# A change to a kernel

A Trainium2 kernel in raw Bass. Each change is traced through the code before it is run; then its result is given, and at the end why.

## The inputs

From the reference program:

~~~python
D_MODEL = 1024
BATCH = 1
SEQ = 256
DEPTH = 1
DA_HEADS = 8
DA_HEAD_DIM = 64
DA_V_DIM = 2 * DA_HEAD_DIM
DA_QK_W = DA_HEADS * 2 * DA_HEAD_DIM
DA_V_W = DA_HEADS * DA_V_DIM
Q_BLOCK = 128
DIL_PAIRS = ((128, 1), (512, 4), (2048, 16))
DIL_HEADS_PER_GROUP = 4
DIL_HEADS = DIL_HEADS_PER_GROUP * len(DIL_PAIRS)
DIL_HEAD_DIM = 64
DIL_W = DIL_HEADS * DIL_HEAD_DIM
DIL_OUT_W = DIL_HEADS_PER_GROUP * DIL_HEAD_DIM
N_BRANCH = 2
IN_COLS = 2 * DA_QK_W + DA_V_W + 3 * DIL_W + N_BRANCH * D_MODEL
ROPE_THETA = 500000.0
ROT_DIM = 16
D_FF = 2816
EPS = 1e-6
NEG = -1e30
N_META = 16
D_HY = 512
HY_GROUPS = 8
HY_SHORT = 3
HY_EMB = 33
HY_BANDS = (HY_EMB - 1) // 2
HY_FFN = 64
HY_TARGET = 1e-2
HY_DECAY_HI = 0.3
HY_DECAY_LO = 1.5
D_RG = 1024
RG_HEADS = 8
RG_HEAD_DIM = D_RG // RG_HEADS
RG_CONV = 4
RG_C = 8.0
PEER_HEADS = 8
N_KEYS = 128
N_EXPERTS = N_KEYS * N_KEYS
D_KEY = 256
D_HALF = D_KEY // 2
PEER_TOPK = 16
PEER_CHUNK = 16
D_IN = 3 * D_HY + 2 * D_RG + 2 * D_MODEL
def setup_inputs(seed=0):
    out = dict(first_inputs(seed))
    for name, value in second_inputs(seed + 1).items():
        if name != "x":
            out[name + "_2"] = value
    return out
def setup_inputs(seed=0):
    import zlib
    import numpy as np
    out = dict(_drawn_inputs(seed))
    spreads = {}
    factors = {'g_final_2': 8.287,
     'g_mix_2': 2.815,
     'b_gate_2': 7.675,
     'hy_conv_b_2': 2.895,
     'hy_b1_2': 2.889,
     'hy_freq_2': 8.0,
     'rg_gate_b_2': 27.47,
     'g_ffn_2': 30.728,
     'rg_conv_b_2': 6.03}
    for name, (base, spread) in spreads.items():
        noise = np.random.default_rng([zlib.crc32(name.encode()), seed]).standard_normal(out[name].shape)
        drawn = base * np.exp(spread * noise) if base else spread * noise
        out[name] = __import__('jax').numpy.asarray(drawn.astype(out[name].dtype))
    for name, factor in factors.items():
        out[name] = (out[name] * factor).astype(out[name].dtype)
    return out
~~~

## The kernel

This version passes the check below. Parts that the changes do not touch are left out, as marked.

~~~python
import math
from contextlib import ExitStack
import numpy as np
import concourse.bass as bass
from concourse import mybir
F32 = mybir.dt.float32
F32R = mybir.dt.float32r
I32 = mybir.dt.int32
U32 = mybir.dt.uint32
BF16 = mybir.dt.bfloat16
ALU = mybir.AluOpType
ACT = mybir.ActivationFunctionType
AX = mybir.AxisListType
P = 128
D = 1024
KT = D // P
T = 256
# ... lines 18 to 21 left out
EPS = 1e-6
DA_H = 8
# ... lines 24 to 61 left out
    by, hi, lo, before, slot = [], [], [], [], []
# ... lines 63 to 107 left out
LT = [(0, P), (P, P), (2 * P, NM)]
# ... lines 109 to 118 left out
def build(nc, x_d, meta_d, pos_d, stream_d, cols_d, w1_d, w2_d, w3_d, zt_d, decay_d, dft_d, idft_d, mask_d, sq_d, keys_d, out_d):
    with ExitStack() as ctx:
# ... lines 121 to 134 left out
        ident, swap, ones = square[:, 0, :], square[:, 1, :], square[:, 2, :]
# ... lines 136 to 138 left out
        sub_root_t, sub_rstd_t = stat[:, 0, 16:32], stat[:, 1, 16:32]
# ... lines 140 to 156 left out
        ps = ctx.enter_context(nc.psum_tensor("ps", [P, 8, 512], F32))
# ... lines 158 to 208 left out
        first = s.at
# ... lines 210 to 228 left out
        s = Space(arena, first + 4 * T)
        oa = s.take(DA_H, T)
        s.take(DA_H, T)
        merged = s.take(KT, T)
# ... lines 233 to 277 left out
        chunk_done = sem("chunk_done")
# ... lines 279 to 305 left out
        qk_ready = sem("qk_ready")
        va_copied, vd_copied, gate_copied = sem("va_copied"), sem("vd_copied"), sem("gate_copied")
        da_scores, da_nbias, da_exp, da_mixed = sem("da_scores"), sem("da_nbias"), sem("da_exp"), sem("da_mixed")
        da_turned, da_tcopied, da_out, ot_ready = sem("da_turned"), sem("da_tcopied"), sem("da_out"), sem("ot_ready")
        dl_scores, dl_nbias, dl_exp, dl_prob = sem("dl_scores"), sem("dl_nbias"), sem("dl_exp"), sem("dl_prob")
        dl_turned, dl_tcopied, dl_out, od_ready = sem("dl_turned"), sem("dl_tcopied"), sem("dl_out"), sem("od_ready")
        sub_sq, sub_sum, sub_var, sub_std, oa_ready = sem("sub_sq"), sem("sub_sum"), sem("sub_var"), sem("sub_std"), sem("oa_ready")
        sg_ready, merged_ready = sem("sg_ready"), sem("merged_ready")
        rg_tap, hy_tap, rg_sig, ix_ready = sem("rg_tap"), sem("hy_tap"), sem("rg_sig"), sem("ix_ready")
        rgg_copied, gg_gelu, gl_sig, rg_square = sem("rgg_copied"), sem("gg_gelu"), sem("gl_sig"), sem("rg_square")
        hy_conv, rg_conv, vx_ready = sem("hy_conv"), sem("rg_conv"), sem("vx_ready")
        vt_turned, vt_ready, spec_ready, ys_ready = sem("vt_turned"), sem("vt_ready"), sem("spec_ready"), sem("ys_ready")
        conv_out, hy_ready = sem("conv_out"), sem("hy_ready")
        rg_gated, rg_tanh, rg_den, rg_sqrt, rg_ready, decay_ready = (
            sem("rg_gated"), sem("rg_tanh"), sem("rg_den"), sem("rg_sqrt"), sem("rg_ready"), sem("decay_ready"))
        merged2_ready = sem("merged2_ready")
        lam_e, sp_ready, rg_rate = sem("lam_e"), sem("sp_ready"), sem("rg_rate")
        pq_copied, sc_out, sc_copied = sem("pq_copied"), sem("sc_out"), sem("sc_copied")
        cv_ready, ce_ready, ew_ready, ew_turned, ewt_ready = (
            sem("cv_ready"), sem("ce_ready"), sem("ew_ready"), sem("ew_turned"), sem("ewt_ready"))
        sel_ready, g_token, g_copied, g_gated, late_gated = sem("sel_ready"), sem("g_token"), sem("g_copied"), sem("g_gated"), sem("late_gated")
        gelu_ready, peer_act = sem("gelu_ready"), sem("peer_act")
        xt_turned, xt_ready, xt_added = sem("xt_turned"), sem("xt_ready"), sem("xt_added")
        half_out, part_out = sem("half_out"), sem("part_out")
        tok_summed, tok_std, tok_rstd = sem("tok_summed"), sem("tok_std"), sem("tok_rstd")
        tok_scaled, tok_scaled_act, tok_turned, out_act, out_dve = sem("tok_scaled"), sem("tok_scaled_act"), sem("tok_turned"), sem("out_act"), sem("out_dve")
        stored = sem("stored")
# ... lines 333 to 343 stand in the diff
        def ffn_up(base, j):
            return base + (1 if j == 0 else 3 * j)
        def ffn_down(base, j):
            return base + (3 * FT - 1 if j == FT - 1 else 3 * j + 4)
        def hi_part(c):
            if c >= START["experts"]:
                return peer_hi[:, SLOT[c], :]
            if SLOT[c] >= 2 * NW:
                return low_hi[:, SLOT[c] - 2 * NW, :]
            return main_hi[:, SLOT[c], :] if SLOT[c] < NW else more_hi[:, SLOT[c] - NW, :]
        def qk_bank(n):
            return ps[:, (4, 5, 2, 3, 0, 1)[n] if n < 6 else (4, 5, 3, 0)[(n - 6) % 4], :]
        def mix_bank(n):
            return ps[:, 4 + n % 4, 0:T]
        def in2_bank(n):
            return ps[:, (4, 5, 2, 3, 0, 1)[n % 6], :]
        def side_bank(n):
            return ps[:, (6, 7, 4, 5)[n % 4], :]
        def wq_bank(n):
            return ps[:, (1, 3)[n] if n < 2 else 4 + n % 2, :]
        def squares_at(n):
            return squared if n in (0, 2, 4) else sq
        def running(n, w):
            return squares_at(n)[:, 0, 0:w] if n in (2, 4, 6) else ps[:, 6, 512 - L:512 - L + w]
        def later(n, i, step):
            return i * step + n if step else n
        def expert_u(e):
# ... lines 371 to 433 left out
        def _(pool):
# ... lines 435 to 445 left out
            def ffn(base, first):
                for r in range(first, 4):
# ... lines 448 to 453 left out
            nc.gpsimd.memset(eps_half, 4.0 * EPS).then_inc(eps_set, 1)
            pool.wait_ge(eps_set, 1)
            nc.gpsimd.memset(eps_full, EPS).then_inc(eps_set, 1)
# ... lines 457 to 506 left out
        def _(act_e):
# ... lines 508 to 516 left out
            def root(n, w, half=False):
                act_e.wait_ge(ssq_ready, sums_before(n) + 1)
                for p, c in token_tiles(w):
                    ins = A(root_t[0:p, c], ps[0:p, 6, c], ACT.Sqrt, scale=(4.0 if half else 1.0) / D, bias=(eps_half if half else eps_full)[0:p, :])
                ins.then_inc(std_ready, 1)
            def sqrt_table():
                A(spare, eps_full, ACT.Sqrt)
# ... lines 524 to 526 left out
            def token_roots(f, base):
                def summed(n, src, into):
                    A(squares_tok[:, n, :], src, ACT.Square, accum_out=into).then_inc(tok_summed, 1)
                    if n:
                        act_e.wait_ge(tok_summed, 3 * f + n + 1)
                        act_e.wait_ge(part_ready, 2 * f + n)
                        A(root_t[:, n - 1:n], into, ACT.Sqrt, scale=4.0 / D, bias=sums_of[:, n - 1, 2:3]).then_inc(tok_std, 1)
# ... lines 534 to 557 left out
            sqrt_table()
# ... lines 559 to 626 left out
            sqrt_table()
# ... lines 628 to 660 left out
                    for q in range(2):
                        A(da_p[:, hd % 2, 2 * c + q, :], ps[:, 2 * (hd % 2) + c, q * T:(q + 1) * T], ACT.Exp,
                          bias=small[:, 48 + 8 * (hd % 2) + 2 * c + q:49 + 8 * (hd % 2) + 2 * c + q],
                          accum_out=small[:, 80 + 8 * (hd % 2) + 2 * c + q:81 + 8 * (hd % 2) + 2 * c + q]).then_inc(da_exp, 1)
            da_exps(0)
            for hd in range(DA_H):
                if hd + 1 < DA_H:
                    da_exps(hd + 1)
                hi_to(START["gates"] + hd + 3)
                act_e.wait_ge(da_turned, hd + 1)
                if hd >= 2:
                    act_e.wait_ge(da_out, hd - 1)
                A(da_at[:, hd % 2, :], ps[:, 6, :], ACT.Copy).then_inc(da_tcopied, 1)
            def dl_exps(j):
                act_e.wait_ge(dl_nbias, 2 * (j + 1))
                o = 98 + 10 * (j % 2)
                for q in range(2):
                    A(dl_p[j % 2][:, :, q, :], dl_p[j % 2][:, :, q, :], ACT.Exp, bias=small[:, o + q:o + 1 + q],
                      accum_out=small[:, o + 6 + q:o + 7 + q]).then_inc(dl_exp, 1)
            def dl_copy(j):
                act_e.wait_ge(dl_turned, j + 1)
                if j >= 2:
                    act_e.wait_ge(dl_out, j // 2)
                A(dl_pt[j % 2][:, :, :, :].rearrange("p a b c -> p a (b c)"), ps[:, 3 * (j % 2):3 * (j % 2) + 3, :], ACT.Copy).then_inc(dl_tcopied, 1)
            act_e.wait_ge(da_out, DA_H)
            A(ot[:, DA_H - 1, :], ps[:, 7, 0:T], ACT.Copy).then_inc(ot_ready, 1)
            for pair in range(DIL_H // 2):
# ... lines 688 to 693 stand in the diff
                if pair == 0:
                    act_e.wait_ge(dl_scores, 2)
                    for hd in range(DA_H):
                        act_e.wait_ge(ot_ready, hd + 1)
# ... lines 698 to 705 stand in the diff
            hi_to(START["proj_a"] + 2)
            act_e.wait_ge(gate_copied, 13)
            A(sg[:, 0:13, :], sg[:, 0:13, :], ACT.Sigmoid).then_inc(sg_ready, 1)
            act_e.wait_ge(gate_copied, 2 * KT)
            A(sg[:, 13:16, :], sg[:, 13:16, :], ACT.Sigmoid).then_inc(sg_ready, 1)
            for n in range(KT):
                hi_to(START["proj_a"] + n + 3)
                act_e.wait_ge(merged_ready, n + 1)
                A(merged_parts[:, 0, n, :], mix_bank(n), ACT.Copy).then_inc(merged_hi, 1)
            for n in range(KT):
                hi_to(START["out1"] + n + 4)
                if n == KT - 2:
                    sqrt_table()
                act_e.wait_ge(chunk_done, START["out1"] + n + 1)
                squared_in(3, n, out1_bank(n))
                if n == KT - 1:
                    root(3, T)
                A(h[:, n, 0:T], out1_bank(n), ACT.Copy, scale=col("g_post_mix", n)).then_inc(gy_ready, 1)
            for k in range(KT):
                act_e.wait_ge(x_ready, KT + k + 1)
                scaled_hi(4, k, "g_pre_ffn2")
            hi_to(START["ffn2"] + 4)
            root(4, T)
            ffn(1, START["ffn2"])
            sqrt_table()
            hi_to(START["rgx"] + 2)
# ... lines 732 to 787 left out
            for d in range(2):
                act_e.wait_ge(rg_den, d + 1)
                A(m_g[d][:, :, :], m_g[d][:, :, :], ACT.Sqrt).then_inc(rg_sqrt, 1)
# ... lines 791 to 809 left out
            for k in range(KT):
                hi_to(START["out2"] + k + 3)
                if k == KT - 1:
                    sqrt_table()
# ... lines 814 to 890 left out
            sqrt_table()
# ... lines 892 to 900 left out
            for n, (t, b) in enumerate(((0, 0), (0, 1), (1, 1))):
                act_e.wait_ge(xt_added, (1, 2, 4)[n])
                A(sq_out[:, n, :], x_tok[:, t, b * 512:(b + 1) * 512], ACT.Square, accum_out=sum_t[:, t, b:b + 1]).then_inc(tok_summed, 1)
                if n:
                    act_e.wait_ge(tok_summed, 6 + n + 1)
                    act_e.wait_ge(part_out, t + 1)
                    A(root_t[:, t:t + 1], sum_t[:, t, 1:2], ACT.Sqrt, scale=1.0 / D, bias=sum_t[:, t, 2:3]).then_inc(tok_std, 1)
# ... lines 908 to 911 left out
        def _(dve):
# ... lines 913 to 961 left out
            def residual_by_token(f, base, name):
# ... lines 963 to 966 left out
                V.tensor_scalar(sums_of[:, 0, 2:3], sums_of[:, 0, 0:1], 4.0 / D, 4.0 * EPS, ALU.mult, ALU.add).then_inc(part_ready, 1)
# ... lines 968 to 970 left out
                V.tensor_scalar(sums_of[:, 1, 2:3], sums_of[:, 1, 0:1], 4.0 / D, 4.0 * EPS, ALU.mult, ALU.add).then_inc(part_ready, 1)
# ... lines 972 to 1040 left out
            def ffn(f, base):
                def one(n, done, buf):
# ... lines 1043 to 1045 left out
                    V.tensor_tensor(both, both, rstd_out[:, 0:T].unsqueeze(1).to_broadcast([P, 2, T]), ALU.mult).then_inc(scaled, 1)
# ... lines 1047 to 1084 left out
            def between(n):
                if n in (7, 10, 13):
                    m = (n - 7) // 3
                    tn = LT[m][1]
# ... lines 1089 to 1148 left out
            def gate_scale(n):
                dve.wait_ge(chunk_done, START["gates"] + n + 1)
                V.tensor_tensor(sg[:, n, :], gate_bank(n), rstd_out[:, 0:T], ALU.mult).then_inc(gate_copied, 1)
# ... lines 1152 to 1168 left out
            for hd in range(DA_H):
# ... lines 1170 to 1174 left out
                gate_scale(hd)
# ... lines 1176 to 1178 left out
                dve.wait_ge(dl_scores, j // 2 + 1)
                if j >= 2:
                    dve.wait_ge(dl_turned, j - 1)
                p, o = dl_p[j % 2], 98 + 10 * (j % 2)
                for g in range(3):
                    link(V.tensor_tensor(p[:, g, :, :], ps[:, 3 * (j % 2) + g, :].rearrange("p (q k) -> p q k", q=2), mask[:, g, :, :], ALU.add))
                for q in range(2):
                    V.tensor_reduce(small[:, o + q:o + 1 + q], p[:, :, q, :], AX.XY, ALU.max, negate=True).then_inc(dl_nbias, 1)
            def dl_probs(j):
                dve.wait_ge(dl_exp, 2 * (j + 1))
                p, o = dl_p[j % 2], 98 + 10 * (j % 2)
                link(V.reciprocal(small[:, o + 8:o + 10], small[:, o + 6:o + 8]))
                for q in range(2):
                    V.tensor_scalar(p[:, :, q, :], p[:, :, q, :], small[:, o + 8 + q:o + 9 + q], None, ALU.mult).then_inc(dl_prob, 1)
            def dl_take(pair):
                dve.wait_ge(dl_out, pair + 1)
                V.tensor_copy(odt[:, pair, :], ps[:, 7, 0:T]).then_inc(od_ready, 1)
            dl_max(0)
            gate_scale(DA_H)
            dl_max(1)
            gate_scale(DA_H + 1)
            dl_probs(0)
            dl_probs(1)
            gate_scale(DA_H + 2)
            gate_scale(DA_H + 3)
            gate_scale(DA_H + 4)
            dl_max(2)
            dl_max(3)
            dl_probs(2)
            dl_probs(3)
# ... lines 1209 to 1220 stand in the diff
                dve.wait_ge(oa_hi, hd + 1)
                low_part(oa_parts, oa, hd).then_inc(oa_lo, 1)
            gate_scale(15)
            dve.wait_ge(sg_ready, 2)
            dve.wait_ge(chunk_done, START["proj_a"])
            def merged_low(n):
                dve.wait_ge(merged_hi, n + 1)
                V.tensor_tensor(merged_parts[:, 1, n, :], mix_bank(n), merged_parts[:, 0, n, :].bitcast(F32), ALU.subtract).then_inc(merged_lo, 1)
            for n in range(KT):
                link(V.tensor_tensor(merged[:, n, :], acc(n), sg[:, 8 + n, :], ALU.mult))
            for n in range(KT):
                dve.wait_ge(chunk_done, START["proj_a"] + n + 1)
                link(V.tensor_tensor(mix_bank(n), mix_bank(n), sg[:, n, :], ALU.mult))
                V.tensor_tensor(mix_bank(n), merged[:, n, :], mix_bank(n), ALU.add).then_inc(merged_ready, 1)
                if n:
                    merged_low(n - 1)
            merged_low(KT - 1)
            add_squares(3)
            residual(3)
            add_squares(4, lambda k: scaled_lo(2, k - 3, "g_pre_ffn2") if k >= 3 else None)
            for k in range(KT - 3, KT):
                scaled_lo(2, k, "g_pre_ffn2")
            lo(START["ffn2"] + 4)
            keep_rstd(4)
            ffn(1, START["ffn2"])
            residual_by_token(1, START["ffn2"], "g_post_ffn2")
# ... lines 1247 to 1290 left out
            def rate(d):
# ... lines 1292 to 1294 left out
                V.tensor_tensor(r_g[d][:, :, :], r_g[d][:, :, :], small[:, 160 + 8 * d:168 + 8 * d].unsqueeze(2).to_broadcast([P, RT, tokens]), ALU.mult).then_inc(rg_rate, 1)
# ... lines 1296 to 1436 left out
            for t in range(2):
                link(V.tensor_copy(tif[:, t, :, :], tiu[:, t, :, :]))
                pair = tv[:, t, :, :].rearrange("p (h c) k -> p h c k", c=2)
                for i0, i1, js, at in ROWS:
                    ins = V.tensor_tensor(cand[:, t, :, at:at + (i1 - i0) * js].rearrange("p h (i j) -> p h i j", j=js),
                                          pair[:, :, 0, i0:i1].unsqueeze(3).to_broadcast([P, PH, i1 - i0, js]),
                                          pair[:, :, 1, 0:js].unsqueeze(2).to_broadcast([P, PH, i1 - i0, js]), ALU.add)
# ... lines 1444 to 1446 left out
                V.tensor_tensor(ew[:, 2, t, :].rearrange("p (h k) -> p h k", k=TOPK), cv[:, t, :, :],
                                cv[:, t, :, 0:1].to_broadcast([P, PH, TOPK]), ALU.subtract).then_inc(cv_ready, 1)
# ... lines 1449 to 1451 left out
            link(V.tensor_copy(every.rearrange("p i k h -> p i (k h)"), io16.unsqueeze(2).to_broadcast([P, TOPK, PH * TOPK])))
# ... lines 1453 to 1466 left out
            for t in range(2):
                keyf = tif[:, t, :, :].rearrange("p (h c) k -> p c k h", c=2)
                link(V.tensor_copy(key_b[:, t, :].rearrange("p (c k h) -> p c k h", c=2, k=TOPK), keyf))
                for c in range(2):
                    spot = spot_b[:, c, t, :].rearrange("p (k h) -> p k h", h=PH)
                    key = key_b[:, t, :].rearrange("p (c k h) -> p c k h", c=2, k=TOPK)[:, c, :, :]
                    link(V.tensor_tensor(hot, spot.unsqueeze(1).to_broadcast([P, TOPK, TOPK, PH]), every, ALU.is_equal))
                    link(V.tensor_tensor(hot, hot, key.unsqueeze(2).to_broadcast([P, TOPK, TOPK, PH]), ALU.mult))
# ... lines 1475 to 1481 left out
            V.tensor_tensor(wts, wts, small[:, 208:224].unsqueeze(2).to_broadcast([P, 2 * PH, TOPK]), ALU.mult).then_inc(ew_ready, 1)
# ... lines 1483 to 1492 left out
            def of_pair(tokens, n, wide):
                return tokens[:, 8 * n:8 * n + 8].unsqueeze(2).to_broadcast([P, 8, wide])
            def tables(n):
                V.tensor_tensor(place_hot[n % 2], iota[:, 0:16].unsqueeze(1).to_broadcast([P, 8, 16]), of_pair(first_place, n, 16), ALU.is_equal)
                link(V.tensor_tensor(row_hot, iota[:, 0:8].unsqueeze(1).to_broadcast([P, 8, 8]), of_pair(first_row, n, 8), ALU.is_equal))
                link(V.tensor_tensor(row_weight[n % 2], row_hot, of_pair(weight, n, 8), ALU.mult))
            def select(q):
# ... lines 1500 to 1503 left out
                V.tensor_tensor(second, iota.unsqueeze(1).to_broadcast([P, 4, NK]), second_key[:, 4 * q:4 * q + 4].unsqueeze(2).to_broadcast([P, 4, NK]), ALU.is_equal)
                hot = place_hot[q // 2 % 2][:, t, :].unsqueeze(2).to_broadcast([P, 4, 8, 16])
                row = row_weight[q // 2 % 2][:, t, :].unsqueeze(3).to_broadcast([P, 4, 8, 16])
# ... lines 1507 to 1591 left out
            def part_of(t, b):
                V.tensor_scalar(sum_t[:, t, 2:3], sum_t[:, t, b:b + 1], 1.0 / D, EPS, ALU.mult, ALU.add).then_inc(part_out, 1)
# ... lines 1594 to 1626 left out
        def _(pe):
            M = nc.tensor.matmul
            def land(c):
                pe.wait_ge(landed[c % NS], 16 * (c // NS + 1))
            def tile_whole(c, out, rhs, nk, slot_cols):
                land(c)
                for k in range(nk):
                    ins = M(out, ring[:, c % NS, slot_cols + k * P:slot_cols + (k + 1) * P], rhs(k), start=(k == 0), stop=(k == nk - 1))
                return ins
            def low(c, i=0, step=0):
                pe.wait_ge(lo_pool if BY[c] == "pool" else lo_dve, later(LO[c], i, step))
            def product(out, c, cols_at, parts, start, stop):
                w_hi, w_lo = hi_part(c)[:, cols_at:cols_at + P], ring_lo[:, c % NS, cols_at:cols_at + P]
                M(out, w_hi, parts[0], start=start, stop=False, skip_group_check=True)
                M(out, w_hi, parts[1], start=False, stop=False, skip_group_check=True)
                return M(out, w_lo, parts[0], start=False, stop=stop, skip_group_check=True)
            def tile(c, out, parts, ready=None, beside=None):
                low(c)
                for k in range(KT):
                    if ready:
                        pe.wait_ge(ready[0], ready[1] + k + 1)
                    ins = product(out, c, k * P, parts(k), k == 0, k == KT - 1)
                    if beside:
                        if k == KT - 1:
                            ins.then_inc(chunk_done, 1)
                        beside(k)
                return ins
            def h_real(k):
                return h_parts[0][:, k, NM:L], h_parts[1][:, k, NM:L]
# ... lines 1656 to 1662 stand in the diff
                pe.wait_ge(sq_added, added_before(n) + KT - 1 - (n in LAST_APART))
                for t, (t0, tn) in enumerate(LT[0:2] if w == T else LT):
                    ins = M(ps[0:tn, 6, t:t + 1], squares_at(n)[:, 0, t0:t0 + tn], ones[:, 0:1], start=(t == 0), stop=n not in LAST_APART, skip_group_check=True)
                if n in LAST_APART:
                    pe.wait_ge(sq_ready, KT * (sums_before(n) + 1))
                    for t, (t0, tn) in enumerate(LT[0:2]):
                        ins = M(ps[0:tn, 6, t:t + 1], squares_at(n)[:, KT - 1, t0:t0 + tn], ones[:, 0:1], start=False, stop=True, skip_group_check=True)
                ins.then_inc(ssq_ready, 1)
            def spread_rstd(n, w=T):
                pe.wait_ge(rstd_ready, sums_before(n) + 1)
                for t, (t0, tn) in enumerate(LT[0:2] if w == T else LT):
                    ins = spread(ps[:, 7, t0:t0 + tn], rstd_t[0:tn, t:t + 1], tn)
                ins.then_inc(rstd_spread, 1)
            def warm_up(n, bank=6):
                for _ in range(n):
                    M(ps[:, bank, T:T + P], ident, ident, start=True, stop=True)
            def opening(first, outs, begins, parts, hi_sem, lo_sem, seen, n=None, late=(0, 0, 0, 0), w=T, sum_at=None, spread_at=None, spread_low=KT - 1):
                for step in range(KT + max(late)):
                    if step < KT:
                        pe.wait_ge(hi_sem, seen + step + 1)
                    for m, out in enumerate(outs):
                        c, k = first + m, step - late[m]
                        if not 0 <= k < KT:
                            continue
                        if k == 0:
                            low(c)
                        M(out, hi_part(c)[:, k * P:(k + 1) * P], parts(k)[0], start=(k == 0 and begins[m]), stop=False, skip_group_check=True)
                        M(out, ring_lo[:, c % NS, k * P:(k + 1) * P], parts(k)[0], start=False, stop=False, skip_group_check=True)
# ... lines 1691 to 1696 left out
                for pair in range(0, len(outs), 2):
                    for k in range(KT):
                        pe.wait_ge(lo_sem, seen + k + 1)
                        for m in (pair, pair + 1):
                            ins = M(outs[m], hi_part(first + m)[:, k * P:(k + 1) * P], parts(k)[1], start=False, stop=(k == KT - 1), skip_group_check=True)
                            if k == KT - 1:
                                ins.then_inc(chunk_done, 1)
                        if n is not None and pair == 0 and spread_at is None and k == spread_low:
                            spread_rstd(n, w)
            pe.wait_ge(warm_set, 1)
            for _ in range(13):
                M(ps[:, 7, 0:T], warm[:, 0:P], warm, start=True, stop=True)
            def ffn(f, base):
# ... lines 1710 to 1725 left out
                def first(j, buf, i=0, step=0):
                    half(j, buf, 0, i, step)
                    half(j, buf, 1, i, step)
                def second(j, buf, begin, end, i=0, step=0):
                    c = ffn_down(base, j)
                    low(c, i, step)
                    for t in range(2):
                        a_hi, a_lo = (part[:, buf, t * P:(t + 1) * P] for part in ffn_act)
                        for b in range(2):
                            w_hi, w_lo = (part[:, b * 512:(b + 1) * 512] for part in (hi_part(c), ring_lo[:, c % NS, :]))
                            M(by_token(t, b), a_hi, w_hi, start=begin, stop=False)
                            M(by_token(t, b), a_hi, w_lo, start=False, stop=False)
                            ins = M(by_token(t, b), a_lo, w_hi, start=False, stop=end)
# ... lines 1739 to 1741 left out
                def turn(m, i=0, step=0):
                    pe.wait_ge(act_ready, i * 2 + (f * FT + m - 1) if step else f * FT + m - 1)
                    first(m, m % 2, i, 2 * step)
# ... lines 1745 to 1756 left out
                if f == 0:
# ... lines 1758 to 1761 left out
                    M(ps[0:FW, 7, 0:L], w1[0:2 * HB + 1, :], zt[0:2 * HB + 1, :], start=True, stop=True).then_inc(flt_pe, 1)
# ... lines 1763 to 1765 left out
                    M(ps[0:FW, 7, 0:L], w2[0:FW, :], hdn[0:FW, :], start=True, stop=True).then_inc(flt_pe, 1)
# ... lines 1767 to 1774 left out
            def turn_back(f):
                for n, (t, b) in enumerate(((0, 0), (1, 0), (0, 1), (1, 1))):
                    pe.wait_ge(*((y_scaled, 3 * f + n + 1) if n < 3 else (y_scaled_act, f + 1)))
                    for k in range(4 * b, 4 * b + 4):
                        ins = nc.tensor.transpose(turned_x(k)[:, t * P:(t + 1) * P], y_tok[:, t, k * P:(k + 1) * P], ident)
# ... lines 1780 to 1783 left out
            def between(n):
# ... lines 1785 to 1787 left out
                if n in (8, 11, 14):
                    m = (n - 8) // 3
                    t0, tn = LT[m]
# ... lines 1791 to 1794 left out
                    for d in range(2):
                        where = slice(0, P) if m < 2 else end_rows(d)
                        positions = slice(m, T, 2) if m < 2 else slice(T, L)
                        ins = M(ps[where, 1 + d, :], hdn[0:FW + 1, positions], w3[0:FW + 1, d * HY:(d + 1) * HY], start=True, stop=True)
                    ins.then_inc(flt_pe, 1)
                if n in (17, 20):
# ... lines 1801 to 1803 left out
                    for odd in range(2):
                        M(ps[:, 1 + odd, :], dft[:, odd, d, 0:P], src[:, odd, :], start=True, stop=False)
                    for odd in range(2):
                        rows = end_rows(2 * odd + d)
                        ins = M(ps[:, 1 + odd, :], dft_end[rows, 0:P], src[rows, 2, :], start=False, stop=True)
                    ins.then_inc(flt_pe, 1)
                if n == 23:
                    pe.wait_ge(flt_k, 10)
                    for m in range(3):
                        for d, src in ((0, ksum), (1, kdif)):
                            rows = slice(0, P) if m < 2 else end_rows(d)
                            table = dft[:, m, d, P:FW_T] if m < 2 else dft_end[rows, P:FW_T]
                            ins = M(ps[end_rows(d), 1 + d, :], table, src[rows, m, :], start=(m == 0), stop=(m == 2))
# ... lines 1817 to 1819 left out
            M(ps[:, 1, 0:2], ones, small[:, 0:2], start=True, stop=True).then_inc(lam_sum, 1)
# ... lines 1821 to 1826 left out
                tile(START["qk"] + n, qk_bank(n)[:, 0:T], h_real).then_inc(chunk_done, 1)
                for m in range(turned, min(turned + 2, n)):
                    between(m + 1)
                    turned = m + 1
            pe.wait_ge(flt_k, 12)
            pe.wait_ge(qk_ready, 26)
            for name, width, b0 in (("va", D, 0), ("vd", 3 * DIL_H * DH, 4)):
                if b0:
                    pe.wait_ge(qk_ready, 28)
                for k in range(KT):
                    c = START[name] + k
                    low(c)
                    for t in range(2):
                        tokens = slice(NM + t * P, NM + (t + 1) * P)
                        for n in range(2):
                            w = min(512, width - 512 * n)
                            for m, (a, b) in enumerate(((0, hi_part(c)), (0, ring_lo[:, c % NS, :]), (1, hi_part(c)))):
                                ins = M(ps[:, b0 + 2 * t + n, 0:w], h_parts[a][:, k, tokens], b[:, n * 512:n * 512 + w], start=(k == 0 and m == 0), stop=(k == KT - 1 and m == 2))
                    ins.then_inc(chunk_done, 1)
            pe.wait_ge(va_copied, 4)
            def da_score(hd):
                if hd >= 2:
                    pe.wait_ge(da_exp, 4 * (hd - 1))
                for c in range(2):
                    r0 = DH * c
                    for q in range(2):
                        ins = M(ps[:, 2 * (hd % 2) + c, q * T:(q + 1) * T], qk[r0:r0 + DH, hd, q * P:(q + 1) * P], qk[r0:r0 + DH, 8 + hd, :], start=True, stop=True)
# ... lines 1854 to 1860 stand in the diff
            def da_values(hd):
                pe.wait_ge(da_tcopied, hd + 1)
                if hd:
                    pe.wait_ge(ot_ready, hd)
                for kt in range(2):
                    ins = M(ps[:, 7, 0:T], va[:, kt, hd * P:(hd + 1) * P], da_at[:, hd % 2, kt * T:(kt + 1) * T], start=(kt == 0), stop=(kt == 1))
                ins.then_inc(da_out, 1)
            da_score(0)
            for hd in range(DA_H):
                if hd + 1 < DA_H:
                    da_score(hd + 1)
                if hd == 0:
                    pe.wait_ge(vd_copied, 4)
                gate_tile(hd)
                if hd:
                    da_values(hd - 1)
                pe.wait_ge(da_mixed, 2 * (hd + 1))
                for kt in range(2):
                    for q in range(2):
                        ins = nc.tensor.transpose(ps[:, 6, kt * T + q * P:kt * T + (q + 1) * P], da_a[:, hd % 2, q, kt * P:(kt + 1) * P], ident)
                ins.then_inc(da_turned, 1)
            def dl_score(pair):
                if pair:
                    pe.wait_ge(dl_tcopied, 2 * pair)
                else:
                    pe.wait_ge(gate_copied, DA_H)
                for g in range(3):
                    for q in range(2):
                        for r in range(2):
                            r0, n = DH * r, (DIL_H * g + 2 * pair) // 2
                            ins = M(ps[:, 3 * r + g, q * T:(q + 1) * T], qk[r0:r0 + DH, 16 + n, q * P:(q + 1) * P], qk[r0:r0 + DH, 22 + n, :], start=True, stop=True)
                ins.then_inc(dl_scores, 1)
            def head_sums(hd):
                pe.wait_ge(sub_sq, hd + 1)
                if hd == 0:
# ... lines 1896 to 1904 stand in the diff
                    for kt in range(2):
                        for q in range(2):
                            ins = nc.tensor.transpose(ps[:, 3 * (j % 2) + g, kt * T + q * P:kt * T + (q + 1) * P], dl_p[j % 2][:, g, q, kt * P:(kt + 1) * P], ident)
                ins.then_inc(dl_turned, 1)
# ... lines 1909 to 1915 stand in the diff
                    for r in range(2):
                        r0, g, kt = DH * r, n // 2, n % 2
                        at = (DIL_H * g + 2 * pair + r) * DH
                        ins = M(ps[r0:r0 + DH, 7, 0:T], vd[:, kt, at:at + DH], dl_pt[r][:, g, kt, :], start=(n == 0), stop=(n == 5), skip_group_check=True)
                ins.then_inc(dl_out, 1)
            dl_score(0)
            da_values(DA_H - 1)
            gate_tile(DA_H)
            pe.wait_ge(ot_ready, DA_H)
            gate_tile(DA_H + 1)
            gate_tile(DA_H + 2)
            gate_tile(DA_H + 3)
            dl_turn(0)
            dl_turn(1)
# ... lines 1930 to 1949 stand in the diff
                ins = tile_whole(c, acc(n), lambda k: odt[:, k, :], 2, (n % 4) * 2 * P)
                if n % 4 == 3:
                    ins.then_inc(chunk_done, 1)
            for n in range(KT):
                if n >= 4:
                    pe.wait_ge(merged_lo, n - 3)
                elif n == 2:
                    pe.wait_ge(gate_copied, 16)
                tile(START["proj_a"] + n, mix_bank(n), lambda k: (oa_parts[:, 0, k, :], oa_parts[:, 1, k, :]), (oa_lo, 0) if n == 0 else None).then_inc(chunk_done, 1)
            def merged_of(k):
                return merged_parts[:, 0, k, :], merged_parts[:, 1, k, :]
            pe.wait_ge(merged_ready, 1)
            opening(START["out1"], [out1_bank(0), out1_bank(1)], (True, True), merged_of, merged_hi, merged_lo, 0)
            for n in range(2, KT):
                if n >= 4:
                    pe.wait_ge(gy_ready, n - 3)
                tile(START["out1"] + n, out1_bank(n), merged_of).then_inc(chunk_done, 1)
            warm_up(4, 5)
            sum_of(3)
            warm_up(2, 5)
            spread_rstd(3)
            warm_up(6)
            ffn(1, START["ffn2"])
            turn_back(1)
            opening(START["rgx"], [in2_bank(m)[:, 0:L] for m in range(4)], (True,) * 4, lambda k: (early_rgx[0][:, k, :], early_rgx[1][:, k, :]),
                    early_hi, early_lo, 0, 6, (0, 0, KT, KT), L, KT + 1, KT + 6)
            for n in range(4, RT):
# ... lines 1977 to 1985 left out
            for d in range(2):
                w = L if d == 0 else T
                for g in range(2):
                    c = START["rggate"] + 2 * d + g
                    land(c)
                    for t in range(RT):
# ... lines 1992 to 1998 left out
                        M(side_bank(n)[:, 0:w], ring[:, c % NS, t * P:(t + 1) * P], xc[d][:, t, :], start=True, stop=True).then_inc(rg_gated if t < RT - 1 else chunk_done, 1)
                    if d == 0 and g == 0:
                        pe.wait_ge(vx_ready, HYT)
                        for n, (t0, tn) in enumerate(LT):
                            positions = slice(n, T, 2) if n < 2 else slice(T, L)
                            for c in range(HYT):
                                ins = nc.tensor.transpose(ps[0:tn, n, c * P:(c + 1) * P], hu[:, c, positions], ident)
                            ins.then_inc(vt_turned, 1)
            def spectrum(n):
                if n == 0:
                    pe.wait_ge(vt_ready, 6)
                    for odd in range(2):
                        for d in range(2):
                            M(ps[:, 2 * odd + d, :], dft[:, odd, d, 0:P], vt(odd), start=True, stop=False)
                    for odd in range(2):
                        for d in range(2):
                            rows = end_rows(2 * odd + d)
                            ins = M(ps[:, 2 * odd + d, :], dft_end[rows, 0:P], vt(2)[rows, :], start=False, stop=True)
                else:
                    pe.wait_ge(ys_ready, 2)
                    for m in range(3):
                        for d in range(2):
                            rows = slice(0, P) if m < 2 else end_rows(d)
                            table = dft[:, m, d, P:FW_T] if m < 2 else dft_end[rows, P:FW_T]
                            ins = M(ps[end_rows(d), d, :], table, vt(m)[rows, :], start=(m == 0), stop=(m == 2))
                ins.then_inc(spec_ready, 1)
            def conv_back(c):
# ... lines 2026 to 2030 left out
                M(out.rearrange("p (a t) -> p a t", a=2), ys[0:3 * NM, 2, 0, at], idft_end[0:3 * NM, :].rearrange("p (t a) -> p a t", a=2), start=True, stop=False)
                for odd in range(2):
                    for d in range(2):
                        ins = M(out[:, odd * P:(odd + 1) * P], ys[:, odd, d, at], idft[:, d, odd:T:2], start=False, stop=(odd == 1 and d == 1))
# ... lines 2035 to 2070 left out
            warm_up(6, 5)
            sum_of(7)
            warm_up(2, 5)
            pe.wait_ge(x_ready, 32)
            spread_rstd(7)
            warm_up(4, 5)
            def key_scores(n):
# ... lines 2078 to 2083 left out
                for t in range(2):
                    ins = M(ps[:, 2 * t + g % 2, (n % 4) * P:(n % 4 + 1) * P], pq[:, n, t * P:(t + 1) * P], keys[:, n, :], start=True, stop=True)
# ... lines 2086 to 2097 left out
            def first(e, i=0, step=0):
# ... lines 2099 to 2103 left out
            def bank_product(e, c, t, b, begin, end):
                a_hi, a_lo = (part[:, e % 3, t * P:(t + 1) * P] for part in peer_part)
                w_hi, w_lo = (part[:, b * 512:(b + 1) * 512] for part in (hi_part(c), ring_lo[:, c % NS, :]))
                M(by_token(t, b), a_hi, w_hi, start=begin, stop=False)
                M(by_token(t, b), a_hi, w_lo, start=False, stop=False)
                return M(by_token(t, b), a_lo, w_hi, start=False, stop=end)
# ... lines 2110 to 2117 left out
            def turn_tokens(t):
                if t:
                    pe.wait_ge(xt_ready, 2)
                for k in range(KT):
                    ins = nc.tensor.transpose(ps[:, 6 + k // 4, k % 4 * P:(k % 4 + 1) * P], x[:, k, NM + t * P:NM + (t + 1) * P], ident)
                ins.then_inc(xt_turned, 1)
            first(0)
            first(1)
            with pe.Fori(0, N_EARLY // 6 - 1) as i:
                for m in range(2, 8):
                    pe.wait_ge(gelu_ready, i * 6 + (m - 1))
                    first(m, i, 6)
            for e in range(N_EARLY - 4, N_EARLY):
                pe.wait_ge(gelu_ready, e - 1)
                first(e)
            pe.wait_ge(ew_ready, 1)
            for n in range(3):
                for t in range(2):
                    ins = nc.tensor.transpose(ps[:, 1 + n, t * P:(t + 1) * P], ew[:, n, t, :], ident)
                ins.then_inc(ew_turned, 1)
            def four(q):
# ... lines 2139 to 2141 left out
                for m in range(4):
                    ins = M(quad_bank(q)[:, m * P:(m + 1) * P], sels[q % 2][0][:, m, :], sels[q % 2][1][:, m, :], start=True, stop=True)
                ins.then_inc(g_token, 1)
            for q in range(QUADS + 1):
                for e in range(up_to(q - 1), up_to(q)):
                    pe.wait_ge(gelu_ready, e - 1)
                    first(e)
# ... lines 2149 to 2157 left out
                    second(m, i=i, step=6, los=3)
            turn_tokens(0)
            first(NA)
            first(NA + 1)
            second(NA)
            turn_tokens(1)
            with pe.Fori(0, N_PAIRS - 1) as i:
                for m in range(2, 8):
                    pe.wait_ge(gelu_ready, i * 6 + (NA + m - 1))
                    first(NA + m, i, 6)
                    second(NA + m - 1, i=i, step=6)
            for e in range(NK - 6, NK - 1):
                pe.wait_ge(gelu_ready, e - 1)
                first(e)
                second(e - 1)
            pe.wait_ge(gelu_ready, NK - 2)
            first(NK - 1)
            def piece_of(e, t, b):
                return bank_product(e, base + expert_v(e), t, b, False, e == NK - 1)
            low(base + expert_v(NK - 2))
            pe.wait_ge(peer_act, NK - 1)
            for t, b in ((0, 0), (0, 1), (1, 0)):
                piece_of(NK - 2, t, b)
            low(base + expert_v(NK - 1))
            pe.wait_ge(peer_act, NK)
            piece_of(NK - 1, 0, 0).then_inc(y_done, 1)
            piece_of(NK - 1, 0, 1).then_inc(y_done, 1)
# ... lines 2185 to 2192 stand in the diff
                        ins = nc.tensor.transpose(turned_back(t, b, j), x_tok[:, t, k * P:(k + 1) * P], ident)
                    ins.then_inc(tok_turned, 1)
def _by_tile(w, t=P):
    k, n = w.shape
    return w.reshape(k // P, P, n // t, t).transpose(2, 1, 0, 3).reshape(n // t, P, -1)
def _by_row(w):
    return w.reshape(w.shape[0] // P, P, w.shape[1])
def _stream(i):
    def lagged(first, second):
        out = [first[0]]
        for j in range(1, len(second)):
            out += [first[j], second[j - 1][None]]
        return out + [second[-1][None]]
    def mlp(gu, down):
        up = _by_tile(gu)
        return lagged([np.stack([up[j], up[FT + j]]) for j in range(FT)], _by_row(down))
    w = i["w_in"][0]
    cuts = np.cumsum([0, D, D, D, 768, 768, 768, D, D])
    qa, ka, va, qd, kd, vd, ga, gb = (w[:, a:b] for a, b in zip(cuts[:-1], cuts[1:]))
    w2 = i["w_in_2"][0]
    cuts = np.cumsum([0, HY, HY, HY, D, D, 2 * D])
    x0, x1, v, rx, rg, gl = (w2[:, a:b] for a, b in zip(cuts[:-1], cuts[1:]))
    pad = np.zeros((D, D - 768), np.float32)
    u = i["peer_u_2"][0].reshape(NK, NK, KT, P).transpose(0, 3, 2, 1).reshape(NK, P, D)
    vv = i["peer_v_2"][0].reshape(NK, NK, D)
    parts = (
        mlp(i["w_gu1"][0], i["w_down1"][0])
# ... lines 2220 to 2254 left out
def _constants():
# ... lines 2256 to 2278 left out
    sq = np.stack([np.eye(P, dtype=f32), swap, np.ones((P, P), f32)], 1)
# ... lines 2280 to 2304 left out
~~~

## The check

Each version is built for the chip and then run in the instruction-level simulator with its race detector on. The run must end, and the outputs must be finite and agree with the reference within bounds. A version can fail by a data race, a semaphore race, a deadlock, NaN or inf, wrong values, a read of memory that it has not written, or a refusal by the build. The simulator fills memory that was never written with NaN and refuses most reads of bytes that still belong to an earlier tile. The race detector takes semaphore waits and drains, with what follows from them, as order. Queue order serves between TensorE's matmuls and transposes, except in the row-tile case below; on another engine it does not order a compute instruction's write after an earlier compute instruction's read, whatever the distance. It also counts as data races, when nothing orders them, two engines on one PSUM bank and 32-partition quadrant, reads included; two matmuls from different row tiles of one tiling mode into one bank and quadrant; and two Pool instructions in which different Q7 cores both read or both write the same 16 partitions, the cores being counted from each operand's start partition. A wait on an engine's compute instruction covers its earlier compute instructions. Most reads of SBUF or PSUM bytes last written under another tensor's name are refused, padding included.

## Change 1, to the kernel above

~~~diff
--- before.py
+++ after.py
@@ -333,11 +333,15 @@
         N_SMALL, N_CONST = 5, 18
         def acc(n):
             return ps[:, n // 2, (n % 2) * T:(n % 2 + 1) * T]
+        def head_sum(c):
+            return ps[:, 7, c:c + 1] if c < DA_H else ps[:, 6, T + c:T + c + 1]
         def token_tiles(w):
             return ((P, slice(0, 2)), (NM, slice(2, 3)))[:1 if w == T else 2]
         def rstd(w):
             return ps[:, 7, 0:w]
         def gate_bank(n):
+            if n == 14:
+                return ps[:, 7, T:2 * T]
             return ps[:, 4 + n % 2 if n < DA_H else 7 if n in (9, 11) else 6, 0:T]
         def real(buf, k):
             return buf[:, k, NM:L]
@@ -688,6 +692,10 @@
                 for j in (2 * pair, 2 * pair + 1):
                     dl_exps(j)
                     hi_to(START["gates"] + DA_H + 3 + j + pair)
+                if pair:
+                    sqrt_table()
+                    act_e.wait_ge(sub_var, 2)
+                    A(sub_root_t, sub_root_t, ACT.Sqrt).then_inc(sub_std, 1)
                 for j in (2 * pair, 2 * pair + 1):
                     hi_to(min(START["gates"] + DA_H + 5 + j + pair, START["proj_b"] - 1))
                     dl_copy(j)
@@ -698,8 +706,6 @@
                         A(merged[:, hd, :], ot[:, hd, :], ACT.Square).then_inc(sub_sq, 1)
                     act_e.wait_ge(dl_out, 1)
                     A(odt[:, 0, :], ps[:, 7, 0:T], ACT.Copy).then_inc(od_ready, 1)
-            act_e.wait_ge(sub_var, 1)
-            A(sub_root_t, sub_root_t, ACT.Sqrt).then_inc(sub_std, 1)
             for hd in range(DA_H):
                 act_e.wait_ge(oa_ready, hd + 1)
                 A(oa_parts[:, 0, hd, :], oa[:, hd, :], ACT.Copy).then_inc(oa_hi, 1)
@@ -1209,12 +1215,14 @@
             gate_scale(DA_H + 5)
             dve.wait_ge(sub_sum, 1)
             f = (1.0 - LAMBDA_INIT) ** -2
-            V.tensor_scalar(sub_root_t, ps[:, 7, 0:2 * DA_H], f / P, f * EPS, ALU.mult, ALU.add).then_inc(sub_var, 1)
+            V.tensor_scalar(sub_root_t[:, 0:DA_H], ps[:, 7, 0:DA_H], f / P, f * EPS, ALU.mult, ALU.add).then_inc(sub_var, 1)
+            V.tensor_scalar(sub_root_t[:, DA_H:2 * DA_H], ps[:, 6, T + DA_H:T + 2 * DA_H], f / P, f * EPS, ALU.mult, ALU.add).then_inc(sub_var, 1)
             dve.wait_ge(sub_std, 1)
             V.reciprocal(sub_rstd_t, sub_root_t).then_inc(sub_rstd, 1)
             gate_scale(14)
-            dl_take(1)
             for hd in range(DA_H):
+                if hd == DA_H - 1:
+                    dl_take(1)
                 dve.wait_ge(sub_spread, hd // 2 + 1)
                 V.scalar_tensor_tensor(oa[:, hd, :], ot[:, hd, :], col("g_subln"), acc(hd), ALU.mult, ALU.mult).then_inc(oa_ready, 1)
             for hd in range(DA_H):
@@ -1656,7 +1664,7 @@
             def h_all(k):
                 return h_parts[0][:, k, :], h_parts[1][:, k, :]
             def spread(out, column, tn):
-                return M(out, column.to_broadcast([tn, P]), ident[0:tn, 0:tn], start=True, stop=True)
+                return nc.tensor.transpose(out, column.to_broadcast([tn, P]), ident[0:tn, 0:tn])
             def sum_of(n, w=T):
                 if n:
                     pe.wait_ge(std_ready, sums_before(n))
@@ -1854,7 +1862,7 @@
                 ins.then_inc(da_scores, 1)
             def gate_tile(n, beside=None):
                 if n >= 2:
-                    pe.wait_ge(gate_copied, n - 1 if n < DA_H or DA_H < n < 13 else n)
+                    pe.wait_ge(gate_copied, n - 1 if n < DA_H or DA_H < n < 13 or n > 13 else n)
                 ins = tile(START["gates"] + n, gate_bank(n), h_real, None, beside)
                 if not beside:
                     ins.then_inc(chunk_done, 1)
@@ -1896,9 +1904,11 @@
                     pe.wait_ge(od_ready, 1)
                 for t in range(2):
                     c = 2 * hd + t
-                    ins = M(ps[:, 7, c:c + 1], merged[:, hd, t * P:(t + 1) * P], ones[:, 0:1], start=True, stop=True)
+                    ins = M(head_sum(c), merged[:, hd, t * P:(t + 1) * P], ones[:, 0:1], start=True, stop=True)
                 if hd == DA_H - 1:
                     ins.then_inc(sub_sum, 1)
+            def sums_beside(first):
+                return lambda k: head_sums(first + k // 2) if k % 2 else None
             def dl_turn(j):
                 pe.wait_ge(dl_prob, 2 * (j + 1))
                 for g in range(3):
@@ -1909,7 +1919,7 @@
             def dl_values(pair):
                 pe.wait_ge(dl_tcopied, 2 * (pair + 1))
                 if pair:
-                    pe.wait_ge(sub_var, 1)
+                    pe.wait_ge(sub_var, 2)
                 else:
                     pe.wait_ge(gate_copied, DA_H + 4)
                 for n in range(6):
@@ -1930,20 +1940,21 @@
             gate_tile(DA_H + 4)
             dl_score(1)
             dl_values(0)
-            gate_tile(DA_H + 5, head_sums)
+            gate_tile(DA_H + 5, sums_beside(0))
+            gate_tile(14, sums_beside(4))
             dl_turn(2)
             dl_turn(3)
-            gate_tile(14)
-            dl_values(1)
+            gate_tile(15)
             pe.wait_ge(sub_rstd, 1)
+            pe.wait_ge(dl_tcopied, 4)
             for hd in range(DA_H):
                 for t in range(2):
                     c = 2 * hd + t
                     ins = spread(acc(hd)[:, t * P:(t + 1) * P], sub_rstd_t[:, c:c + 1], P)
                 if hd % 2:
                     ins.then_inc(sub_spread, 1)
+            dl_values(1)
             pe.wait_ge(od_ready, DIL_H // 2)
-            gate_tile(15)
             pe.wait_ge(oa_ready, DA_H)
             for n in range(KT):
                 c = START["proj_b"] + n // 4
@@ -2185,8 +2196,11 @@
             piece_of(NK - 2, 1, 1).then_inc(chunk_done, 1)
             piece_of(NK - 1, 1, 0).then_inc(y_done, 1)
             piece_of(NK - 1, 1, 1).then_inc(chunk_done, 1)
+            warm_up(8, 7)
             for t in range(2):
                 for b in range(2):
+                    if t and not b:
+                        warm_up(5, 7)
                     pe.wait_ge(*((tok_scaled_act, t + 1) if b == t else (tok_scaled, t + 1)))
                     for j in range(4):
                         k = 4 * b + j
~~~

### Trace

1. The hunks, in order.
- `head_sum(c)`: columns 0..7 stay in bank 7, columns 8..15 move to bank 6 at `T + c` (264..271). `gate_bank(14)` moves from bank 6 `0:T` to bank 7 `T:2*T`.
- ACT: the `sub_root_t` Sqrt moves inside the pair loop (pair 1, before `dl_copy(2)`, `dl_copy(3)`) and waits `sub_var` 2; `sqrt_table()` is added.
- DVE: the `sub_var` op is split into a bank 7 read and a bank 6 read; `dl_take(1)` moves before `oa` head 7.
- `spread` becomes a PE transpose.
- `gate_tile` waits `n - 1` for n > 13.
- `head_sums` writes through `head_sum`; `sums_beside` is new; `dl_values(1)` waits `sub_var` 2.
- PE order becomes gate 13, 14, `dl_turn(2)`, `dl_turn(3)`, gate 15, spreads, `dl_values(1)`, with a new wait `dl_tcopied` 4.
- Tail: `warm_up(8, 7)` and `warm_up(5, 7)`.

2. Banks with DA_H = 8: gates 8, 10, 12, 13, 15 use bank 6 `0:T`; 9 and 11 use bank 7 `0:T`; 14 now uses bank 7 `256:512`. Waits on `gate_copied`: gate 13 needs 13, gate 14 needs 13 (was 14), gate 15 needs 14 (was 15). `gate_scale(n)` raises the count to n + 1.

3. Gate 13 with `sums_beside(0)`: k = 1, 3, 5, 7 give heads 0..3, c = 0..7, bank 7. `head_sums(0)` waits `od_ready` 1, ACT's copy of `ps[:, 7, 0:T]` into `odt[:, 0]`, so those writes follow that read. Their `start=True` clears bank 7 bits only, and the open group is in bank 6. `chunk_done` rides on the k = 7 product; `beside(7)` is issued after it.

4. Gate 14 writes bank 7 `256:512`. Earlier readers of bank 7: `gate_scale(11)` (count 12, covered by the wait for 13) and the `odt` copy (covered in step 3). The group's first matmul clears the bits of columns 0..7 but keeps the data, which DVE only reads. The next bank 7 readers come after `sub_sum`, which rides on the last matmul of `beside(7)`; matmuls complete in program order. Bank 7 is ordered.

5. Gate 14's `sums_beside(4)`: k = 1 gives `head_sums(4)`, c = 8, 9, so `M(ps[:, 6, 264:265], ...)` with 128 output partitions, all four quadrants of bank 6. Who else is on bank 6 then? DVE's `gate_scale(DA_H + 5)`:
`dve.wait_ge(chunk_done, START["gates"] + n + 1)`, then `V.tensor_tensor(sg[:, 13, :], gate_bank(13), ...)` reading `ps[:, 6, 0:T]` and raising `gate_copied` to 14.
That read is released as gate 13 finishes, which is when PE starts gate 14.

6. Does any PE wait before that matmul follow `gate_scale(13)`? The waits since gate 13 are:
- `gate_copied` 13: with `n > 13` true the value is `n - 1` = 13, met by `gate_scale(12)`, not by `gate_scale(13)`.
- `sub_sq` 5..8: ACT's Squares in pair 0, behind `dl_scores` 2 and `ot_ready`; all are earlier than gate 13's end.
- `low(c)` for gate 14: a wait on `lo_pool` or `lo_dve`. Where this increment is issued is left out, but the printed DVE stream goes from `gate_scale(DA_H + 5)` to `dve.wait_ge(sub_sum, 1)` with no `lo` call between. `sub_sum` comes from the end of gate 14, so a `lo_dve` increment after that wait would hang. A `lo_dve` increment is therefore at or ahead of the read; one issued inside `gate_scale` after the read is excluded by its two printed lines.
In the other direction, the read waits only for gate 13's `chunk_done`, not for heads 4..7. So the TensorE writes to bank 6 columns 264..271 and the VectorE read of columns 0..255 have no order. The Trainium skill, "PSUM — Partial Sum Buffer", states that two engines on one bank and quadrant collide even at disjoint columns, and the check counts that as a data race. In the old code all sixteen sums went to bank 7 and gate 14 waited for count 14.

7. Gate 15 writes bank 6 `0:T` after `gate_copied` 14, so after `gate_scale(13)`. DVE's new second op reads `ps[:, 6, 264:272]` after that `gate_scale`, behind `sub_sum`. PE's waits ahead of gate 15: `dl_prob` 6 and 8 (issued before `gate_scale(13)`), `gate_copied` 14, and `low`. `sub_rstd` 1 is waited only after `gate_tile(15)`. No printed wait puts gate 15's writes after that bank 6 read; only the unseen placement of `low` could. This is a second probable bank 6 conflict, later than the one in step 6.

8. `dl_values(1)` writes bank 7 `0:T` after `dl_tcopied` 4, `sub_var` 2 and `sub_rstd` 1. DVE's `gate_scale(14)` reads bank 7 `256:512` right after the reciprocal that raises `sub_rstd`. No PE wait on `gate_copied` 15 or `oa_ready` stands before `dl_values(1)`; the old wait for 15 in gate 15 is gone. A third unordered pair, on bank 7, later still. `dl_take(1)` itself is closed by `dl_out` 2.

9. Deadlock? ACT pair 1: `dl_exps(2)`, `dl_exps(3)`, then `sub_var` 2. DVE reaches `sub_var` after `dl_probs(3)` (needs `dl_exp` 8, already issued) and `sub_sum`. PE reaches `sub_sum` needing `od_ready` 1 and `sub_sq` 8, both from pair 0. The `hi_to` after j = 3 reaches `START["gates"] + 15`; whether that includes gate 14's and 15's parts depends on the left-out body. Then Sqrt, `dl_copy(2)` (needs `dl_turned` 3, `dl_out` 1), `dl_copy(3)`, `dl_tcopied` 4, spreads, `oa` heads 0..6, `dl_values(1)`, `dl_take(1)`, `od_ready` 2. The printed waits form no cycle.

10. Spreads write `acc(hd)`, banks 0..3; `dl_copy(2)` reads banks 0..2 and `dl_copy(3)` banks 3..5. The new `pe.wait_ge(dl_tcopied, 4)` covers both. `sub_spread` steps once per bank, so DVE reads bank m while PE writes bank m + 1. `sub_var` 2 needs both DVE increments, and `sub_root_t[:, 8:16]` maps to c = 8..15 at columns 264..271, as written.

11. `spread` as a transpose: the broadcast input `[tn, 128]` gives `[128, tn]` with each row holding the column values, the same result, fp32 into fp32 PSUM. Whether a zero-step input is accepted by the transpose builder, the Trainium skill does not say. The tail warm-ups write bank 7 `256:384`; the readers of bank 7 there and `turned_back` are left out.

12. Weighing. A refusal of the broadcast transpose would come first, at build, but no printed line or stated rule shows one. Step 6 is an unordered pair on every schedule, since the detector judges by waits: `head_sums(4)` into bank 6 against `gate_scale(13)`. Steps 7 and 8 are further conflicts of the same kind, met later. The forecast is a data race on PSUM bank 6.

Verdict before the run: it fails with a data race (chance of passing: 6 in 100).

### Result

The version failed with a data race.

~~~text
PsumBankConflict: PSUM bank conflict (core 0): DVE READ(ps) and the earlier PE WRITE(ps) both use PSUM bank 6, partitions 0-31, and nothing orders them: the earlier instruction is PE instruction #2760 and engine DVE is only synchronized with PE instructions through #2726.
Prior Instruction I-9050 :  PE Matmult out=[dt.float32@ps_set+3343:[[4096, 128], [1, 1]]] in=[dt.float32@square_set+256:[[384, 128], [1, 1]], dt.float32@arena_set+9344:[[32768, 128], [1, 128]]] start_tensor_calc=True stop_tensor_calc=True tile_size=(128, 128) tile_position=(0, 0)  update:S[sub_sum]++1
Current Instruction I-3868 : DVE TensorTensor wait:S[chunk_done]>=124 out=[dt.float32@arena_set+17408:[[32768, 128], [1, 256]]] in=[dt.float32@ps_set+3072:[[4096, 128], [1, 256]], dt.float32@rstd_out_set:[[272, 128], [1, 256]]] op=AluOpType.mult  update:S[gate_copied]++1
~~~

## Trying a fix

Step 6 found it: PE instruction #2760 writes offset 3343, bank 6 column 271, head 7's last sum; DVE's wait for 124 is `gate_scale(13)`, reading from 3072. Heads 4 to 7 need `gate_copied` 14. Steps 7 and 8 need `sub_var` 2 before gate 15 and `gate_copied` 15 before `dl_values(1)`.

~~~diff
--- before.py
+++ after.py
@@ -1901,4 +1901,6 @@
             def head_sums(hd):
                 pe.wait_ge(sub_sq, hd + 1)
+                if hd == DA_H // 2:
+                    pe.wait_ge(gate_copied, DA_H + 6)
                 if hd == 0:
                     pe.wait_ge(od_ready, 1)
@@ -1920,5 +1922,5 @@
                 pe.wait_ge(dl_tcopied, 2 * (pair + 1))
                 if pair:
-                    pe.wait_ge(sub_var, 2)
+                    pe.wait_ge(gate_copied, 15)
                 else:
                     pe.wait_ge(gate_copied, DA_H + 4)
@@ -1945,4 +1947,5 @@
             dl_turn(2)
             dl_turn(3)
+            pe.wait_ge(sub_var, 2)
             gate_tile(15)
             pe.wait_ge(sub_rstd, 1)
~~~

Each write now follows the bank's last DVE read. `gate_scale(13)` needs only gate 13, the `sub_var` pair only gate 14's sums, and `gate_scale(14)` lies before DVE's wait for `sub_spread`, so the printed waits close no cycle. Count 15 also implies both `sub_var` increments. What remains open is the left-out code around the tail warm-ups in bank 7 and the moved ACT work, which could hold a fault that this one hid. A pass is the likelier outcome. Chance of passing: 84 in 100.

The patched version passed the check.

The pass confirms the printed waits and finds no fault in the tail or the moved ACT work. The patched version was not run on a chip. It cures the fault.

"`gate_scale(13)` needs only gate 13" is false: it also stands behind `dl_probs(3)`. In the same way the `sub_var` pair stands behind `gate_scale(13)` as well as needing gate 14's sums. Gate 14's products after k = 1 lose their overlap with that read. Restoring gate 14's wait for 14 would also order it.

## Why change 1 failed

The rule comes from the check and from the Trainium skill, "PSUM — Partial Sum Buffer": two engines on one bank and quadrant need an order, even at disjoint columns. Before the change all sixteen sums went to bank 7, beside gate 13 in bank 6, and gate 14 waited for `gate_copied` 14.

On a chip an overlap would raise `PSUM_COLLISION` and could corrupt the read, per that page; not run.

The trace in hindsight. Steps 5 and 6 decided it. The message names `head_sums(7)`, c = 15, where step 12 named `head_sums(4)`; both belong to the same unordered group.

Step 6 rested partly on the left-out placement of the `low(c)` increment; the result shows it gives no order. The doubts of steps 9 and 11 are settled for build and simulator, since the patched version keeps the `hi_to` calls, the broadcast transpose and the warm-ups. The pairs of steps 7 and 8 were never reported or run on their own, and whether left-out code already ordered the pair of step 7 is not shown; the patched version orders both by printed waits.

To carry over. When a change moves small matmul outputs into spare columns of a PSUM bank, list every other engine's access to that bank and quadrant in the same window, and check that a wait or a drain, or what follows from them, orders each pair in one direction or the other. Recount any loosened wait such as `n - 1` against the increment of the read it used to cover.
